# Gated DeltaNet layer, then mLSTM layer, with RMS norms

A Trainium2 kernel in Tile, and a series of changes to it. Each change is traced through the code, then its result is given.

The eight token chunks of `x` stay in SBUF; `prenorm` normalises and transposes them into `h_hi` and `h_lo`, and `proj_t` multiplies weight columns split into high and low parts against these in PSUM. For each of eight heads the gated delta layer prepares decay matrices, inverts a triangular system by 32-wide blocks and merges, and scans eight chunks with a running state `S`; the mLSTM layer follows the same plan with its own gates and without the inversion. `gate_and_out` normalises, gates, projects and adds each chunk's result back into `x`. GpSimd, Vector, Scalar and Tensor engines share the work, with small DRAM tiles used to reshape or broadcast rows. Tile orders every access and hands out the slots of each tag, so a tile waits for its slot until the earlier holder's last access.

## The inputs

The reference program's inputs, by name, type and shape:

~~~text
x: float32 [1, 1024, 1024]
norm_w: float32 [2, 1024]
final_norm_w: float32 [1024]
gdn_w_in: float32 [1, 1024, 6160]
gdn_conv_w: float32 [1, 4, 4096]
gdn_a_log: float32 [1, 8]
gdn_dt_bias: float32 [1, 8]
gdn_norm_w: float32 [1, 256]
gdn_w_out: float32 [1, 2048, 1024]
mlstm_w_in: float32 [1, 1024, 8208]
mlstm_conv_w: float32 [1, 4, 2048]
mlstm_i_bias: float32 [1, 8]
mlstm_f_bias: float32 [1, 8]
mlstm_norm_w: float32 [1, 256]
mlstm_w_out: float32 [1, 2048, 1024]
~~~

## The kernel

This version passes the check below.

~~~python
from contextlib import ExitStack
import concourse.bass as bass
import concourse.tile as tile
from concourse import mybir
from concourse.masks import make_identity
from concourse._compat import with_exitstack
F32 = mybir.dt.float32
F32R = mybir.dt.float32r
BF16 = mybir.dt.bfloat16
AF = mybir.ActivationFunctionType
ALU = mybir.AluOpType
AX = mybir.AxisListType
PSUM = bass.MemoryType.PSUM
P = 128
T = 1024
D = 1024
NT = T // P
KT = D // P
H = 8
DK = 128
DV = 256
ET = DV // P
QK = H * DK
DI = H * DV
EPS = 1e-6
NEG = -1e30
BLK = 32
NB = P // BLK
DIAG = BLK * P + BLK
HT = 4
TH = HT * P
@with_exitstack
def hybrid_kernel(ctx, tc, x_in, norm_w, final_norm_w, gdn_w_in, gdn_conv_w, gdn_a_log, gdn_dt_bias, gdn_norm_w,
                  gdn_w_out, mlstm_w_in, mlstm_conv_w, mlstm_i_bias, mlstm_f_bias, mlstm_norm_w, mlstm_w_out, out):
    nc = tc.nc
    mm = nc.tensor.matmul
    V, A, G = nc.vector, nc.scalar, nc.gpsimd
    const = ctx.enter_context(tc.tile_pool(name="const", bufs=1))
    big = ctx.enter_context(tc.tile_pool(name="big", bufs=1))
    wp = ctx.enter_context(tc.tile_pool(name="wp", bufs=2))
    hp = ctx.enter_context(tc.tile_pool(name="hp", bufs=2))
    sp = ctx.enter_context(tc.tile_pool(name="sp", bufs=2))
    dp = ctx.enter_context(tc.tile_pool(name="dp", bufs=1, space=bass.MemoryType.DRAM))
    pw = ctx.enter_context(tc.tile_pool(name="pw", bufs=8, space=PSUM))
    banks = {"p": 2, "b": 2, "c": 2, "d": 2}
    def pwork(name, tag="b"):
        return pw.tile([P, 512], F32, tag=tag, bufs=banks[tag], name=name)
    x = [big.tile([P, D], F32, name=f"x{c}") for c in range(NT)]
    for c in range(NT):
        nc.sync.dma_start(x[c], x_in[0, c * P:(c + 1) * P, :])
        if c == 0:
            nw0 = wp.tile([P, D], F32, tag="wraw", bufs=2, name="nw0")
            nc.sync.dma_start(nw0, norm_w[0].partition_broadcast(P))
    ident = const.tile([P, P], F32, name="ident")
    make_identity(nc, ident)
    ones = const.tile([P, P], F32, name="ones")
    G.memset(ones, 1.0)
    tri = sp.tile([P, P], F32, tag="g", name="tri")
    G.affine_select(tri, ones, pattern=[[1, P]], compare_op=ALU.is_ge, fill=0.0, base=0, channel_multiplier=-1)
    tail = sp.tile([P, P], F32, tag="g", name="tail")
    G.affine_select(tail, ones, pattern=[[-1, P]], compare_op=ALU.is_gt, fill=0.0, base=0, channel_multiplier=1)
    cmask = const.tile([P, P], F32, name="cmask")
    G.memset(cmask, 0.0)
    G.affine_select(cmask, cmask, pattern=[[1, P]], compare_op=ALU.is_ge, fill=NEG, base=0, channel_multiplier=-1)
    def block_mask(name, blocks):
        m = const.tile([P, P], F32, name=name)
        G.memset(m, 0.0)
        for j0, j1, i0, i1 in blocks:
            G.memset(m[:, i0:i1], 1.0)
            for base, step in ((-j0, 1), (j1 - 1, -1)):
                G.affine_select(m[:, i0:i1], m[:, i0:i1], pattern=[[0, i1 - i0]], compare_op=ALU.is_ge, fill=0.0,
                                base=base, channel_multiplier=step)
        return m
    dmask = block_mask("dmask", [(b, b + BLK, b, b + BLK) for b in range(0, P, BLK)])
    lmask = {s: block_mask(f"lmask{s}", [(b, b + s, b + s, b + 2 * s) for b in range(0, P, 2 * s)]) for s in (32, 64)}
    mhalf = const.tile([P, 8], F32, name="mhalf")
    G.memset(mhalf, -0.5)
    phalf = const.tile([P, 8], F32, name="phalf")
    G.memset(phalf, 0.5)
    junk = const.tile([P, 512], BF16, name="junk")
    junk_o = const.tile([P, DV], BF16, name="junk_o")
    def columns(src_rows, n, name):
        rows = sp.tile([n, P], F32, tag="w", name=f"{name}_rows")
        nc.scalar.dma_start(rows, src_rows)
        ps = pwork(f"{name}_ps")
        nc.tensor.transpose(ps[:, :n], rows, ident[:n, :n])
        cols = const.tile([P, n], F32, name=name)
        V.tensor_copy(cols, ps[:, :n])
        return cols
    gcw = columns(gdn_conv_w[0].rearrange("t (c p) -> (t c) p", p=P), 4 * 32, "gcw")
    mcw = columns(mlstm_conv_w[0].rearrange("t (c p) -> (t c) p", p=P), 4 * 16, "mcw")
    gnw = columns(gdn_norm_w[0].rearrange("(e p) -> e p", p=P), ET, "gnw")
    mnw = columns(mlstm_norm_w[0].rearrange("(e p) -> e p", p=P), ET, "mnw")
    alog = const.tile([P, H], F32, name="alog")
    nc.scalar.dma_start(alog, gdn_a_log[0].partition_broadcast(P))
    dtb = const.tile([P, H], F32, name="dtb")
    nc.scalar.dma_start(dtb, gdn_dt_bias[0].partition_broadcast(P))
    ibias = const.tile([P, H], F32, name="ibias")
    nc.scalar.dma_start(ibias, mlstm_i_bias[0].partition_broadcast(P))
    fbias = const.tile([P, H], F32, name="fbias")
    nc.scalar.dma_start(fbias, mlstm_f_bias[0].partition_broadcast(P))
    h_hi = big.tile([P, KT, T], F32R, name="h_hi")
    h_lo = big.tile([P, KT, T], F32R, name="h_lo")
    def rstd_of(c, name):
        s2 = sp.tile([P, 2], F32, tag="s2", bufs=4, name=f"{name}_s2")
        ss = sp.tile([P, 1], F32, tag="ss", bufs=8, name=f"{name}_ss")
        for i in range(2):
            A.activation(junk, x[c][:, i * 512:(i + 1) * 512], AF.Square, accum_out=s2[:, i:i + 1])
        V.tensor_tensor(ss, s2[:, 0:1], s2[:, 1:2], ALU.add)
        V.tensor_scalar(ss, ss, 1.0 / D, EPS, ALU.mult, ALU.add)
        G.tensor_tensor(ss, ss, mhalf[:, :1], ALU.pow)
        return ss
    def load_row(src, name):
        t = wp.tile([P, D], F32, tag="wraw", bufs=2, name=name)
        nc.sync.dma_start(t, src.partition_broadcast(P))
        return t
    def prenorm(layer, nw):
        for c in range(NT):
            rstd = rstd_of(c, f"n{layer}_{c}")
            dst = slice(c * P, (c + 1) * P)
            for i in range(2):
                ps = pwork(f"hT{layer}_{c}_{i}", "p").rearrange("p (k t) -> p k t", k=4)
                hn = hp.tile([P, 512], F32, tag="acc", bufs=3, name=f"hn{layer}_{c}_{i}")
                s = slice(i * 512, (i + 1) * 512)
                V.scalar_tensor_tensor(hn, x[c][:, s], rstd, nw[:, s], ALU.mult, ALU.mult)
                for k in range(4):
                    nc.tensor.transpose(ps[:, k, :], hn[:, k * P:(k + 1) * P], ident)
                ks = slice(i * 4, i * 4 + 4)
                A.copy(h_hi[:, ks, dst], ps)
                V.tensor_tensor(h_lo[:, ks, dst], ps, h_hi.bitcast(F32)[:, ks, dst], ALU.subtract)
    def load_w(src, shape, name):
        raw = wp.tile(shape, F32, tag="wraw", bufs=2, name=f"{name}_raw")
        nc.sync.dma_start(raw, src)
        return raw
    def split(raw, name):
        shape = list(raw.shape)
        hi = wp.tile(shape, F32R, tag="ws_hi", bufs=3, name=f"{name}_hi")
        lo = wp.tile(shape, F32R, tag="ws_lo", bufs=3, name=f"{name}_lo")
        A.copy(hi, raw)
        G.tensor_tensor(lo, raw, hi.bitcast(F32), ALU.subtract)
        return hi, lo
    def proj_t(w, c0, n, name):
        shape = [P, KT, n]
        raw = load_w(w[:, c0:c0 + n].rearrange("(k p) n -> p k n", p=P), shape, name)
        parts = [split(raw[:, kh * 4:kh * 4 + 4, :], f"{name}_{kh}") for kh in range(2)]
        res = []
        for half in range(2):
            ps = pwork(f"{name}_ps{half}", "p")
            ts = slice(half * TH, (half + 1) * TH)
            for k in range(KT):
                hi, lo = parts[k // 4]
                for i, (w_, h_) in enumerate(((hi, h_hi), (hi, h_lo), (lo, h_hi))):
                    mm(ps[:n, :], w_[:, k % 4, :], h_[:, k, ts], start=k == 0 and i == 0, stop=k == KT - 1 and i == 2)
            res.append(ps)
        return res
    def conv_silu(pss, cw, ntile, tl, dsts, name):
        col = lambda tap: cw[:, tap * ntile + tl:tap * ntile + tl + 1]
        last = None
        for half, (ps, dst) in enumerate(zip(pss, dsts)):
            A.activation(dst, ps, AF.Copy, scale=col(3))
            if half == 0:
                last = sp.tile([P, 3], F32, tag="last", bufs=3, name=f"{name}_last")
                V.tensor_copy(last, ps[:, TH - 3:])
            for d in (1, 2, 3):
                V.scalar_tensor_tensor(dst[:, d:], ps[:, :TH - d], col(3 - d), dst[:, d:], ALU.mult, ALU.add)
                if half:
                    V.scalar_tensor_tensor(dst[:, :d], last[:, 3 - d:], col(3 - d), dst[:, :d], ALU.mult, ALU.add)
            A.activation(dst, dst, AF.Silu)
    def conv_qk(w, cw, ntile, h, st, name):
        for nm, c0, tl in (("k", QK + h * DK, H + h), ("q", h * DK, h)):
            ps = proj_t(w, c0, P, f"{name}{nm}{h}")
            st[nm] = [hp.tile([P, TH], F32, tag=nm, bufs=3, name=f"{name}{nm}T{h}_{half}") for half in range(2)]
            conv_silu(ps, cw, ntile, tl, st[nm], f"{name}{nm}{h}")
    def load_wout(w, h, nw, name):
        res = []
        for e in range(ET):
            r0 = h * DV + e * P
            raw = load_w(w[r0:r0 + P, :], [P, D], f"{name}_{e}")
            hi = wp.tile([P, D], F32R, tag=f"wo_hi{e}", bufs=1, name=f"{name}_hi{e}")
            lo = wp.tile([P, D], F32R, tag=f"wo_lo{e}", bufs=1, name=f"{name}_lo{e}")
            A.activation(hi, raw, AF.Copy, scale=nw[:, e:e + 1])
            V.scalar_tensor_tensor(lo, raw, nw[:, e:e + 1], hi.bitcast(F32), ALU.mult, ALU.subtract)
            res.append((hi, lo))
        return res
    def gate_and_out(o_ps, r, gate, wo, c, name):
        g = sp.tile([P, DV], F32, tag="g", name=f"{name}_g")
        A.activation(g, o_ps[:, :DV], AF.Copy, scale=r)
        gp = pwork(f"{name}_gp", "d")
        for e in range(ET):
            nc.tensor.transpose(gp[:, e * P:(e + 1) * P], g[:, e * P:(e + 1) * P], ident)
        g3 = g.rearrange("p (e t) -> p e t", e=ET)
        V.tensor_tensor(g3, gp[:, :DV].rearrange("p (e t) -> p e t", e=ET), gate[c // HT][:, :, c % HT * P:(c % HT + 1) * P], ALU.mult)
        ghi = sp.tile([P, ET, P], F32R, tag="ghi", name=f"{name}_ghi")
        glo = sp.tile([P, ET, P], F32R, tag="glo", name=f"{name}_glo")
        A.copy(ghi, g3)
        V.tensor_tensor(glo, g3, ghi.bitcast(F32), ALU.subtract)
        for s in range(0, D, 512):
            ps = pwork(f"{name}_out{s}", "d")
            n = 0
            for e in range(ET):
                hi, lo = wo[e]
                for a, b in ((ghi, hi), (ghi, lo), (glo, hi)):
                    mm(ps, a[:, e, :], b[:, s:s + 512], start=n == 0, stop=n == 3 * ET - 1)
                    n += 1
            V.tensor_tensor(x[c][:, s:s + 512], x[c][:, s:s + 512], ps, ALU.add)
    def rms_factor(o_ps, extra, name):
        r = sp.tile([P, 1], F32, tag="r", bufs=4, name=f"{name}_r")
        A.activation(junk_o, o_ps[:, :DV], AF.Square, accum_out=r)
        V.scalar_tensor_tensor(r, r, 1.0 / DV, extra, ALU.mult, ALU.add)
        G.tensor_tensor(r, r, mhalf[:, :1], ALU.pow)
        return r
    def log1p_exp_neg_abs(t, name):
        z, s, s2, p = (sp.tile([P, H * NT], F32, tag=t, bufs=1, name=f"{name}_{t}") for t in ("t", "xs", "sqr", "pr"))
        V.scalar_tensor_tensor(z, t, -1.0, t, ALU.mult, ALU.max)
        A.activation(z, z, AF.Exp, scale=-1.0)
        V.tensor_scalar(s, z, 2.0, None, ALU.add)
        V.reciprocal(s, s)
        V.tensor_tensor(s, s, z, ALU.mult)
        V.tensor_tensor(s2, s, s, ALU.mult)
        V.tensor_scalar(p, s2, 1.0 / 17, None, ALU.mult)
        for n in (15, 13, 11, 9, 7, 5, 3):
            V.scalar_tensor_tensor(p, p, 1.0 / n, s2, ALU.add, ALU.mult)
        V.scalar_tensor_tensor(p, p, 1.0, s, ALU.add, ALU.mult)
        V.tensor_scalar(p, p, 2.0, None, ALU.mult)
        return p
    hc = lambda t: t.rearrange("p (h c) -> p h c", c=NT)
    prenorm(0, nw0)
    GA = 2 * QK + 2 * DI
    def gate_columns(w, c0, name):
        n = 2 * H
        raw = load_w(w[:, c0:c0 + n].rearrange("(k p) n -> p k n", p=P), [P, KT, n], name)
        wg = sp.tile([P, KT, 2 * n], F32R, tag="nd", bufs=1, name=f"{name}_w")
        A.copy(wg[:, :, :n], raw)
        V.tensor_tensor(wg[:, :, n:], raw, wg.bitcast(F32)[:, :, :n], ALU.subtract)
        gt_ps = pwork(f"{name}_t")
        for half in range(2):
            ps = pwork(f"{name}_ps{half}", "p")
            for k in range(KT):
                for i, h_ in enumerate((h_hi, h_lo)):
                    mm(ps[:2 * n, :], wg[:, k, :], h_[:, k, half * TH:(half + 1) * TH], start=k == 0 and i == 0,
                       stop=k == KT - 1 and i == 1)
            row = hp.tile([2 * n, TH], F32, tag="acc", bufs=3, name=f"{name}_row{half}")
            A.copy(row, ps[:2 * n, :])
            for c in range(HT):
                c_ = (half * HT + c) * 2 * n
                nc.tensor.transpose(gt_ps[:, c_:c_ + 2 * n], row[:, c * P:(c + 1) * P], ident[:2 * n, :2 * n])
        parts = gt_ps[:, :NT * 2 * n].rearrange("p (c n) -> p n c", c=NT)
        res = sp.tile([P, n, NT], F32, tag="td", bufs=1, name=f"{name}_c")
        V.tensor_copy(res, parts[:, :n, :])
        V.tensor_tensor(res, res, parts[:, n:, :], ALU.add)
        return res
    NG = H * NT
    gt = gate_columns(gdn_w_in[0], GA, "ggate")
    gk = lambda name: const.tile([P, H * NT], F32, name=name)
    a_t, beta = gk("a_t"), gk("beta")
    V.tensor_tensor(hc(a_t), gt[:, :H, :], dtb.unsqueeze(2).to_broadcast([P, H, NT]), ALU.add)
    A.activation(hc(beta), gt[:, H:, :], AF.Exp, scale=-1.0)
    V.tensor_scalar(beta, beta, 1.0, None, ALU.add)
    V.reciprocal(beta, beta)
    lp = log1p_exp_neg_abs(a_t, "sp")
    V.scalar_tensor_tensor(a_t, a_t, 0.0, lp, ALU.max, ALU.add)
    A.activation(alog, alog, AF.Exp)
    V.scalar_tensor_tensor(hc(a_t), hc(a_t), -1.0, alog.unsqueeze(2).to_broadcast([P, H, NT]), ALU.mult, ALU.mult)
    gcs, nlam, ekd, dec = gk("gcs"), gk("nlam"), gk("ekd"), gk("dec")
    cum = pwork("cum")
    mm(cum[:, :NG], tri, a_t, start=True, stop=True)
    mm(cum[:, NG:2 * NG], tail, a_t, start=True, stop=True)
    mm(cum[:, 2 * NG:3 * NG], ones, a_t, start=True, stop=True)
    V.tensor_copy(gcs, cum[:, :NG])
    A.activation(nlam, cum[:, :NG], AF.Exp)
    V.tensor_scalar(nlam, nlam, -1.0, None, ALU.mult)
    A.activation(ekd, cum[:, NG:2 * NG], AF.Exp)
    A.activation(dec, cum[:, 2 * NG:3 * NG], AF.Exp)
    gr_ps = pwork("gr_ps")
    nc.tensor.transpose(gr_ps[:NG, :P], gcs, ident)
    gr_sb = sp.tile([NG, P], F32, tag="rr", bufs=1, name="gr_sb")
    V.tensor_copy(gr_sb, gr_ps[:NG, :P])
    g_dram = dp.tile([H, T], F32, name="g_dram")
    nc.sync.dma_start(g_dram.rearrange("h (c t) -> (h c) t", t=P), gr_sb)
    def to_tokens(t, v, e, name):
        vp = pwork(name)
        for c in range(HT):
            nc.tensor.transpose(vp[:, c * P:(c + 1) * P], t[:, c * P:(c + 1) * P], ident)
        A.copy(v[:, :, e * P:(e + 1) * P], vp.rearrange("p (c d) -> p c d", c=HT))
    def gdn_v(h, st):
        st["v"] = [hp.tile([P, HT, DV], F32, tag="v", bufs=2, name=f"gv{h}_h{half}") for half in range(2)]
        for e in range(ET):
            ps = proj_t(gdn_w_in[0], 2 * QK + h * DV + e * P, P, f"gv{h}_{e}")
            t = [hp.tile([P, TH], F32, tag="acc", bufs=3, name=f"gvT{h}_{e}_{half}") for half in range(2)]
            conv_silu(ps, gcw, 32, 2 * H + 2 * h + e, t, f"gv{h}_{e}")
            for half in range(2):
                to_tokens(t[half], st["v"][half], e, f"gvp{h}_{e}_{half}")
        for half, v in enumerate(st["v"]):
            V.tensor_tensor(v, v, st["irk"][:, half * HT:half * HT + HT].unsqueeze(2).to_broadcast([P, HT, DV]),
                            ALU.mult)
    def gdn_z(h, st):
        st["gate"] = [hp.tile([P, ET, TH], F32, tag="gate", bufs=3, name=f"gz{h}_{half}") for half in range(2)]
        for e in range(ET):
            ps = proj_t(gdn_w_in[0], 2 * QK + DI + h * DV + e * P, P, f"gzp{h}_{e}")
            for half in range(2):
                A.activation(st["gate"][half][:, e, :], ps[half], AF.Silu)
    def gdn_prepare(h, st):
        sk = sp.tile([P, NT], F32, tag="sk", name=f"sk{h}")
        sq = sp.tile([P, NT], F32, tag="sq", name=f"sq{h}")
        b = sp.tile([P, NT], F32, tag="b", name=f"b{h}")
        irk = sp.tile([P, NT], F32, tag="irk", name=f"irk{h}")
        eq = sp.tile([P, NT], F32, tag="eq", name=f"eq{h}")
        nb = sp.tile([P, NT], F32, tag="nb", name=f"nb{h}")
        st.update(b=b, eq=eq, irk=irk, kd=[], at=[], nt=[], tt=[])
        nd = sp.tile([NB * NT, BLK, BLK], F32, tag="nd", bufs=1, name=f"nd{h}")
        for half in range(2):
            q, k = st["q"][half], st["k"][half]
            g0 = h * NT + half * HT
            hs, gs = slice(half * HT, half * HT + HT), slice(g0, g0 + HT)
            for nm, t, s in (("k", k, sk), ("q", q, sq)):
                tp = pwork(f"tp{nm}{h}_{half}")
                for c in range(HT):
                    nc.tensor.transpose(tp[:, c * P:(c + 1) * P], t[:, c * P:(c + 1) * P], ident)
                junk = sp.tile([P, TH], F32, tag="sqr", bufs=1, name=f"sqr{nm}{h}_{half}")
                A.activation(junk, tp, AF.Square)
                V.tensor_reduce(s[:, hs], junk.rearrange("p (c d) -> p c d", c=HT), AX.X, ALU.add)
                if nm == "k":
                    kd = hp.tile([P, HT, P], F32, tag="kd", bufs=2, name=f"kd{h}_{half}")
                    V.tensor_tensor(kd, tp.rearrange("p (c d) -> p c d", c=HT),
                                    ekd[:, gs].unsqueeze(2).to_broadcast([P, HT, P]), ALU.mult)
                    st["kd"].append(kd)
            V.tensor_scalar(sk[:, hs], sk[:, hs], EPS, None, ALU.add)
            V.reciprocal(b[:, hs], sk[:, hs])
            V.tensor_tensor(b[:, hs], b[:, hs], beta[:, gs], ALU.mult)
            V.tensor_scalar(nb[:, hs], b[:, hs], -1.0, None, ALU.mult)
            G.tensor_tensor(irk[:, hs], sk[:, hs], phalf[:, :HT], ALU.pow)
            V.tensor_scalar(eq[:, hs], sq[:, hs], 1e-6, EPS * DK, ALU.add, ALU.mult)
            grow_b = hp.tile([P, TH], F32, tag="rowb", bufs=1, name=f"growb{h}_{half}")
            nc.sync.dma_start(grow_b, g_dram[h, half * TH:(half + 1) * TH].partition_broadcast(P))
            at = hp.tile([P, HT, P], F32, tag="at", bufs=3, name=f"at{h}_{half}")
            nt = hp.tile([P, HT, P], F32, tag="nt", bufs=2, name=f"nt{h}_{half}")
            for c in range(HT):
                V.scalar_tensor_tensor(at[:, c, :], grow_b[:, c * P:(c + 1) * P], gcs[:, g0 + c:g0 + c + 1],
                                       cmask, ALU.subtract, ALU.min)
            A.activation(at, at, AF.Exp)
            for c2 in range(0, HT, 2):
                gq = pwork(f"gq{h}_{half}_{c2}").rearrange("p (c n i) -> p c n i", c=2, n=2)
                for c in range(2):
                    s_ = slice((c2 + c) * P, (c2 + c + 1) * P)
                    mm(gq[:, c, 0, :], k[:, s_], k[:, s_], start=True, stop=True)
                    mm(gq[:, c, 1, :], k[:, s_], q[:, s_], start=True, stop=True)
                for c in range(2):
                    cc = c2 + c
                    V.scalar_tensor_tensor(nt[:, cc, :], gq[:, c, 0, :], nb[:, half * HT + cc:half * HT + cc + 1],
                                           at[:, cc, :], ALU.mult, ALU.mult)
                V.tensor_tensor(at[:, c2:c2 + 2, :], gq[:, :, 1, :], at[:, c2:c2 + 2, :], ALU.mult)
            st["at"].append(at)
            st["nt"].append(nt)
            nt_dram = dp.tile([HT, NB * DIAG], F32, tag="nt", bufs=2, name=f"nt_dram{h}_{half}")
            nc.sync.dma_start(nt_dram[:, :P * P].rearrange("c (p i) -> p c i", i=P), nt)
            diag = nt_dram.rearrange("c (b r) -> c b r", r=DIAG)[:, :, :BLK * P]
            diag = diag.rearrange("c b (j i) -> c b j i", i=P)[:, :, :, :BLK]
            for c in range(HT):
                p0 = (half * HT + c) * NB
                nc.sync.dma_start(nd[p0:p0 + NB], diag[c])
            A.activation(grow_b, grow_b, AF.Exp)
            G.tensor_tensor(q, q, grow_b, ALU.mult)
        for j in range(1, BLK - 1):
            n = BLK - 1 - j
            pr = sp.tile([NB * NT, BLK * BLK // 4], F32, tag="pr", bufs=1, name=f"pr{h}_{j}")
            pr = pr[:, :j * n].rearrange("p (c r) -> p c r", c=j)
            G.tensor_tensor(pr, nd[:, :j, j:j + 1].to_broadcast([NB * NT, j, n]),
                            nd[:, j:j + 1, j + 1:].to_broadcast([NB * NT, j, n]), ALU.mult)
            G.tensor_tensor(nd[:, :j, j + 1:], nd[:, :j, j + 1:], pr, ALU.add)
        G.memset(nd.rearrange("p c r -> p (c r)")[:, ::BLK + 1], 1.0)
        st["tb"] = dp.tile([2, HT, P, BLK], F32, tag="tb", bufs=2, name=f"tb_dram{h}")
        nc.sync.dma_start(st["tb"].rearrange("h c (b j) i -> (h c b) (j i)", j=BLK), nd.rearrange("p c r -> p (c r)"))
    def gdn_merge(h, st):
        for half in range(2):
            nt = st["nt"][half]
            td = sp.tile([P, HT, BLK], F32, tag="td", bufs=1, name=f"td{h}_{half}")
            nc.sync.dma_start(td, st["tb"][half].rearrange("c p i -> p c i"))
            tt = hp.tile([P, HT, P], F32, tag="tt", bufs=2, name=f"tt{h}_{half}")
            V.tensor_tensor(tt.rearrange("p c (b i) -> p c b i", i=BLK),
                            td.unsqueeze(2).to_broadcast([P, HT, NB, BLK]),
                            dmask.rearrange("p (b i) -> p b i", i=BLK).unsqueeze(1).to_broadcast([P, HT, NB, BLK]),
                            ALU.mult)
            t_ = sp.tile([P, HT, P], F32, tag="t", bufs=1, name=f"t{h}_{half}")
            V.transpose(t_, tt)
            def minus_m_t(s):
                mt = sp.tile([P, HT, P], F32, tag="sqr", bufs=1, name=f"mt{h}_{half}_{s}")
                V.tensor_tensor(mt, nt, lmask[s].unsqueeze(1).to_broadcast([P, HT, P]), ALU.mult)
                xp = pwork(f"xp{h}_{half}_{s}").rearrange("p (c i) -> p c i", c=HT)
                for c in range(HT):
                    mm(xp[:, c, :], mt[:, c, :], t_[:, c, :], start=True, stop=True)
                return xp
            xp = minus_m_t(32)
            xs = sp.tile([P, HT, P], F32, tag="xs", bufs=1, name=f"xs{h}_{half}")
            A.copy(xs, xp)
            yp = pwork(f"yp{h}_{half}").rearrange("p (c i) -> p c i", c=HT)
            yt = pwork(f"yt{h}_{half}").rearrange("p (c i) -> p c i", c=HT)
            for c in range(HT):
                mm(yp[:, c, :], tt[:, c, :], xs[:, c, :], start=True, stop=True)
            for c in range(HT):
                mm(yt[:, c, :], xs[:, c, :], tt[:, c, :], start=True, stop=True)
            V.tensor_tensor(t_, t_, yp, ALU.add)
            V.tensor_tensor(tt, tt, yt, ALU.add)
            xp = minus_m_t(64)
            xs = sp.tile([P, HT, 64], F32, tag="xs", bufs=1, name=f"xl{h}_{half}")
            A.copy(xs, xp[:, :, :64])
            yt = pwork(f"yl{h}_{half}").rearrange("p (c i) -> p c i", c=HT)
            for c in range(HT):
                mm(yt[:64, c, :64], xs[:, c, :], tt[:, c, 64:], start=True, stop=True)
            A.copy(tt[:64, :, 64:], yt[:64, :, :64])
            st["tt"].append(tt)
    def gdn_scan(h, st, wo):
        S = None
        for c in range(NT):
            half, cc = divmod(c, HT)
            q, k = st["q"][half], st["k"][half]
            s_ = slice(cc * P, (cc + 1) * P)
            col = lambda t: t[:, h * NT + c:h * NT + c + 1]
            v = st["v"][half][:, cc, :]
            if S is None:
                rr = v
            else:
                ks = pwork(f"ks{h}_{c}", "c")
                mm(ks[:, :DV], k[:, s_], S, start=True, stop=True)
                rr = sp.tile([P, DV], F32, tag="rr", bufs=1, name=f"rr{h}_{c}")
                V.scalar_tensor_tensor(rr, ks[:, :DV], col(nlam), v, ALU.mult, ALU.add)
            yp = pwork(f"y{h}_{c}", "c")
            mm(yp[:, :DV], st["tt"][half][:, cc, :], rr, start=True, stop=True)
            w = sp.tile([P, DV], F32, tag="w", name=f"w{h}_{c}")
            A.activation(w, yp[:, :DV], AF.Copy, scale=st["b"][:, c:c + 1])
            Sn = None
            if c < NT - 1:
                spn = pwork(f"sn{h}_{c}", "c")
                mm(spn[:, :DV], st["kd"][half][:, cc, :], w, start=True, stop=True)
                Sn = sp.tile([P, DV + 1], F32, tag="S", name=f"S{h}_{c}")[:, :DV]
                if S is None:
                    V.tensor_copy(Sn, spn[:, :DV])
                else:
                    V.scalar_tensor_tensor(Sn, S, col(dec), spn[:, :DV], ALU.mult, ALU.add)
            op = pwork(f"o{h}_{c}", "c")
            if S is not None:
                mm(op[:, :DV], q[:, s_], S, start=True, stop=False)
            mm(op[:, :DV], st["at"][half][:, cc, :], w, start=S is None, stop=True)
            S = Sn
            r = rms_factor(op, st["eq"][:, c:c + 1], f"g{h}_{c}")
            gate_and_out(op, r, st["gate"], wo, c, f"go{h}_{c}")
    def gdn_head(h):
        st = {}
        conv_qk(gdn_w_in[0], gcw, 32, h, st, "g")
        gdn_prepare(h, st)
        gdn_v(h, st)
        gdn_merge(h, st)
        gdn_z(h, st)
        return st
    st = gdn_head(0)
    for h in range(H):
        wo = load_wout(gdn_w_out[0], h, gnw, f"gwo{h}")
        gdn_scan(h, st, wo)
        if h < H - 1:
            st = gdn_head(h + 1)
    prenorm(1, load_row(norm_w[1], "nw1"))
    MG = 2 * QK + 3 * DI
    w1 = mlstm_w_in[0]
    mt_ = gate_columns(w1, MG, "mgate")
    ig, lf = gk("ig"), gk("lf")
    V.tensor_tensor(hc(ig), mt_[:, :H, :], ibias.unsqueeze(2).to_broadcast([P, H, NT]), ALU.add)
    V.tensor_tensor(hc(lf), mt_[:, H:, :], fbias.unsqueeze(2).to_broadcast([P, H, NT]), ALU.add)
    lp = log1p_exp_neg_abs(lf, "ls")
    V.scalar_tensor_tensor(lf, lf, 0.0, lp, ALU.min, ALU.subtract)
    rp = pwork("rp")
    nc.tensor.transpose(rp[:NG, :P], ig, ident)
    nc.tensor.transpose(rp[:NG, P:2 * P], lf, ident)
    igr, lfr, b_r, m_r, mx = (sp.tile([NG, P], F32, tag=t, bufs=n, name=f"row{i}") for i, (t, n) in
                              enumerate((("w", 2), ("w", 2), ("g", 2), ("g", 2), ("rr", 1))))
    V.tensor_copy(igr, rp[:NG, :P])
    V.tensor_copy(lfr, rp[:NG, P:2 * P])
    V.tensor_tensor_scan(b_r, ones[:NG, :], lfr, 0.0, ALU.mult, ALU.add)
    V.tensor_tensor_scan(m_r, lfr, igr, NEG, ALU.add, ALU.max)
    ep = pwork("ep")
    nc.tensor.transpose(ep[:1, :NG], b_r[:, P - 1:P], ident[:NG, :NG])
    nc.tensor.transpose(ep[:1, NG:2 * NG], m_r[:, P - 1:P], ident[:NG, :NG])
    er = hp.tile([1, 2 * NG], F32, tag="acc", bufs=3, name="er")
    V.tensor_copy(er, ep[:1, :2 * NG])
    me = sp.tile([1, NG], F32, tag="me", bufs=1, name="me")
    G.memset(me, 0.0)
    for h in range(H):
        o = h * NT
        V.tensor_tensor_scan(me[:, o + 1:o + NT], er[:, o:o + NT - 1], er[:, NG + o:NG + o + NT - 1], 0.0, ALU.add,
                             ALU.max)
    mc = pwork("mc")
    nc.tensor.transpose(mc[:NG, :1], me, ident[:1, :1])
    mp = sp.tile([NG, 1], F32, tag="mp", bufs=1, name="mp")
    V.tensor_copy(mp, mc[:NG, :1])
    V.scalar_tensor_tensor(m_r, b_r, mp, m_r, ALU.add, ALU.max)
    V.tensor_tensor(igr, igr, b_r, ALU.subtract)
    V.tensor_tensor(b_r, b_r, m_r, ALU.subtract)
    A.activation(lfr, b_r, AF.Exp, bias=mp)
    A.activation(mx, igr, AF.Exp, bias=b_r[:, P - 1:P])
    A.activation(m_r, m_r, AF.Exp, scale=-1.0)
    m_dram = dp.tile([2, NG, P], F32, name="m_dram")
    nc.sync.dma_start(m_dram[0], b_r)
    nc.sync.dma_start(m_dram[1], lfr)
    mrow = m_dram.rearrange("n (h c) t -> n h (c t)", c=NT)
    alpha, wkey, em = gk("alpha"), gk("wkey"), gk("em")
    for src, dst, scale in ((igr, alpha, 1.0), (mx, wkey, DK ** -0.5), (m_r, em, 1.0)):
        tp = pwork(f"cols_{dst.name}")
        nc.tensor.transpose(tp[:, :NG], src, ident[:NG, :NG])
        V.tensor_scalar(dst, tp[:, :NG], scale, None, ALU.mult)
    def mlstm_project(h):
        st = {"v": []}
        conv_qk(w1, mcw, 16, h, st, "m")
        for half in range(2):
            va = hp.tile([P, HT, DV + 1], F32, tag="v", bufs=2, name=f"mv{h}_h{half}")
            G.memset(va[:, :, DV:DV + 1], 1.0)
            st["v"].append(va)
        for e in range(ET):
            ps = proj_t(w1, 2 * QK + h * DV + e * P, P, f"mv{h}_{e}")
            for half in range(2):
                t = hp.tile([P, TH], F32, tag="acc", bufs=3, name=f"mvT{h}_{e}_{half}")
                A.copy(t, ps[half])
                to_tokens(t, st["v"][half], e, f"mvp{h}_{e}_{half}")
        return st
    def mlstm_gate(h, st):
        st["gate"] = gate = [hp.tile([P, ET, TH], F32, tag="gate", bufs=3, name=f"mg{h}_{half}") for half in range(2)]
        for e in range(ET):
            ps = proj_t(w1, 2 * QK + DI + h * DV + e * P, P, f"mog{h}_{e}")
            for half in range(2):
                A.activation(gate[half][:, e, :], ps[half], AF.Sigmoid)
            ps = proj_t(w1, 2 * QK + 2 * DI + h * DV + e * P, P, f"mz{h}_{e}")
            for half in range(2):
                sz = hp.tile([P, TH], F32, tag="acc", bufs=3, name=f"msz{h}_{e}_{half}")
                A.activation(sz, ps[half], AF.Silu)
                V.tensor_tensor(gate[half][:, e, :], gate[half][:, e, :], sz, ALU.mult)
    def mlstm_prepare(h, st):
        st.update(kd=[], at=[], int=[])
        for half in range(2):
            q, k = st["q"][half], st["k"][half]
            hs = slice(half * TH, (half + 1) * TH)
            g0 = h * NT + half * HT
            rho_b = hp.tile([P, TH], F32, tag="rowb", bufs=1, name=f"rhob{h}_{half}")
            nc.sync.dma_start(rho_b, mrow[0, h, hs].partition_broadcast(P))
            int_b = hp.tile([P, TH], F32, tag="tt", bufs=2, name=f"intb{h}_{half}")
            nc.sync.dma_start(int_b, mrow[1, h, hs].partition_broadcast(P))
            tp = pwork(f"mtp{h}_{half}")
            for c in range(HT):
                nc.tensor.transpose(tp[:, c * P:(c + 1) * P], k[:, c * P:(c + 1) * P], ident)
            kd = hp.tile([P, HT, P], F32, tag="kd", bufs=2, name=f"mkd{h}_{half}")
            V.tensor_tensor(kd, tp.rearrange("p (c d) -> p c d", c=HT),
                            wkey[:, g0:g0 + HT].unsqueeze(2).to_broadcast([P, HT, P]), ALU.mult)
            at = hp.tile([P, HT, P], F32, tag="at", bufs=3, name=f"mat{h}_{half}")
            for c in range(HT):
                V.scalar_tensor_tensor(at[:, c, :], rho_b[:, c * P:(c + 1) * P], alpha[:, g0 + c:g0 + c + 1], cmask,
                                       ALU.add, ALU.min)
            A.activation(at, at, AF.Exp)
            gp_ = pwork(f"mg{h}_{half}").rearrange("p (c i) -> p c i", c=HT)
            for c in range(HT):
                s_ = slice(c * P, (c + 1) * P)
                mm(gp_[:, c, :], k[:, s_], q[:, s_], start=True, stop=True)
            V.scalar_tensor_tensor(at, gp_, DK ** -0.5, at, ALU.mult, ALU.mult)
            V.tensor_tensor(q, q, int_b, ALU.mult)
            st["kd"].append(kd)
            st["at"].append(at)
            st["int"].append(int_b)
    def mlstm_scan(h, st, wo):
        S = None
        for c in range(NT):
            half, cc = divmod(c, HT)
            q = st["q"][half]
            s_ = slice(cc * P, (cc + 1) * P)
            va = st["v"][half][:, cc, :]
            op = pwork(f"mo{h}_{c}", "c")
            if S is not None:
                mm(op[:, :DV + 1], q[:, s_], S, start=True, stop=False)
            mm(op[:, :DV + 1], st["at"][half][:, cc, :], va, start=S is None, stop=True)
            if c < NT - 1:
                spn = pwork(f"msn{h}_{c}", "c")
                mm(spn[:, :DV + 1], st["kd"][half][:, cc, :], va, start=True, stop=True)
                Sn = sp.tile([P, DV + 1], F32, tag="S", name=f"mS{h}_{c}")
                if S is None:
                    V.tensor_copy(Sn, spn[:, :DV + 1])
                else:
                    last = (cc + 1) * P
                    V.scalar_tensor_tensor(Sn, S, st["int"][half][:, last - 1:last], spn[:, :DV + 1], ALU.mult, ALU.add)
                S = Sn
            den = sp.tile([P, 1], F32, tag="den", bufs=4, name=f"den{h}_{c}")
            nq = sp.tile([P, 1], F32, tag="nq", bufs=4, name=f"nq{h}_{c}")
            V.tensor_copy(nq, op[:, DV:DV + 1])
            V.scalar_tensor_tensor(den, nq, -1.0, nq, ALU.mult, ALU.max)
            V.tensor_tensor(den, den, em[:, h * NT + c:h * NT + c + 1], ALU.max)
            V.scalar_tensor_tensor(den, den, EPS, den, ALU.mult, ALU.mult)
            r = rms_factor(op, den, f"m{h}_{c}")
            gate_and_out(op, r, st["gate"], wo, c, f"mo{h}_{c}")
    st = mlstm_project(0)
    mlstm_prepare(0, st)
    for h in range(H):
        mlstm_gate(h, st)
        wo = load_wout(mlstm_w_out[0], h, mnw, f"mwo{h}")
        mlstm_scan(h, st, wo)
        if h < H - 1:
            st = mlstm_project(h + 1)
            mlstm_prepare(h + 1, st)
    fw = load_row(final_norm_w, "fw")
    for c in range(NT):
        rstd = rstd_of(c, f"f{c}")
        V.scalar_tensor_tensor(x[c], x[c], rstd, fw, ALU.mult, ALU.mult)
        nc.sync.dma_start(out[0, c * P:(c + 1) * P, :], x[c])
_INS = ['x', 'norm_w', 'final_norm_w', 'gdn_w_in', 'gdn_conv_w', 'gdn_a_log', 'gdn_dt_bias', 'gdn_norm_w', 'gdn_w_out',
        'mlstm_w_in', 'mlstm_conv_w', 'mlstm_i_bias', 'mlstm_f_bias', 'mlstm_norm_w', 'mlstm_w_out']
_OUTS = [((1, T, D), 'float32')]
def kernel(**inputs):
    import numpy as _np
    import concourse.bacc as _bacc
    from concourse.bass_utils import run_bass_kernel_spmd as _run
    nc = _bacc.Bacc("TRN2", target_bir_lowering=False, num_devices=1, dynamic_dma_scratch_size=1024)
    arrays, args = {}, []
    for name in _INS:
        a = _np.ascontiguousarray(inputs[name])
        arrays[f"in_{name}_dram"] = a
        args.append(nc.dram_tensor(f"in_{name}_dram", a.shape, mybir.dt.from_np(a.dtype), kind="ExternalInput").ap())
    for i, (shape, dtype) in enumerate(_OUTS):
        dt = mybir.dt.from_np(_np.dtype(dtype))
        args.append(nc.dram_tensor(f"out_{i}_dram", shape, dt, kind="ExternalOutput").ap())
    with tile.TileContext(nc, schedule_with_timeline_sim=True) as tc:
        hybrid_kernel(tc, *args)
    r = _run(nc, [arrays], core_ids=[0])
    return r.results[0]["out_0_dram"]
~~~

## The check

Each version is built for the chip and then run in the instruction-level simulator with its race detector on. The run must end, and the outputs must be finite and agree with the reference within bounds. A version can fail by a data race (a PSUM bank conflict among them), a semaphore race, a deadlock, NaN or inf, wrong values, a read of memory that it has not written, or a refusal by the build. The simulator fills memory that was never written with NaN and refuses most reads of bytes that still belong to an earlier tile. Tile gives a tile its slot at its first write; tiles of one tag take their slots in the order in which the code first writes them, while other ready work may be reordered; a deadlock over slots is found when the kernel is built.

## Change 1, to the kernel above

~~~diff
--- before.py
+++ after.py
@@ -55,9 +55,9 @@
     make_identity(nc, ident)
     ones = const.tile([P, P], F32, name="ones")
     G.memset(ones, 1.0)
-    tri = sp.tile([P, P], F32, tag="g", name="tri")
+    tri = sp.tile([P, P], F32, tag="sqr", bufs=1, name="tri")
     G.affine_select(tri, ones, pattern=[[1, P]], compare_op=ALU.is_ge, fill=0.0, base=0, channel_multiplier=-1)
-    tail = sp.tile([P, P], F32, tag="g", name="tail")
+    tail = sp.tile([P, P], F32, tag="xs", bufs=1, name="tail")
     G.affine_select(tail, ones, pattern=[[-1, P]], compare_op=ALU.is_gt, fill=0.0, base=0, channel_multiplier=1)
     cmask = const.tile([P, P], F32, name="cmask")
     G.memset(cmask, 0.0)
@@ -175,11 +175,14 @@
         res = []
         for e in range(ET):
             r0 = h * DV + e * P
-            raw = load_w(w[r0:r0 + P, :], [P, D], f"{name}_{e}")
             hi = wp.tile([P, D], F32R, tag=f"wo_hi{e}", bufs=1, name=f"{name}_hi{e}")
             lo = wp.tile([P, D], F32R, tag=f"wo_lo{e}", bufs=1, name=f"{name}_lo{e}")
-            A.activation(hi, raw, AF.Copy, scale=nw[:, e:e + 1])
-            V.scalar_tensor_tensor(lo, raw, nw[:, e:e + 1], hi.bitcast(F32), ALU.mult, ALU.subtract)
+            for s in range(0, D, 512):
+                raw = wp.tile([P, 512], F32, tag="woraw", bufs=2, name=f"{name}_{e}_{s}")
+                nc.sync.dma_start(raw, w[r0:r0 + P, s:s + 512])
+                A.activation(hi[:, s:s + 512], raw, AF.Copy, scale=nw[:, e:e + 1])
+                V.scalar_tensor_tensor(lo[:, s:s + 512], raw, nw[:, e:e + 1], hi.bitcast(F32)[:, s:s + 512], ALU.mult,
+                                       ALU.subtract)
             res.append((hi, lo))
         return res
     def gate_and_out(o_ps, r, gate, wo, c, name):
@@ -291,10 +294,10 @@
             for half in range(2):
                 to_tokens(t[half], st["v"][half], e, f"gvp{h}_{e}_{half}")
         for half, v in enumerate(st["v"]):
-            V.tensor_tensor(v, v, st["irk"][:, half * HT:half * HT + HT].unsqueeze(2).to_broadcast([P, HT, DV]),
+            G.tensor_tensor(v, v, st["irk"][:, half * HT:half * HT + HT].unsqueeze(2).to_broadcast([P, HT, DV]),
                             ALU.mult)
     def gdn_z(h, st):
-        st["gate"] = [hp.tile([P, ET, TH], F32, tag="gate", bufs=3, name=f"gz{h}_{half}") for half in range(2)]
+        st["gate"] = [hp.tile([P, ET, TH], F32, tag="gate", bufs=2, name=f"gz{h}_{half}") for half in range(2)]
         for e in range(ET):
             ps = proj_t(gdn_w_in[0], 2 * QK + DI + h * DV + e * P, P, f"gzp{h}_{e}")
             for half in range(2):
@@ -520,7 +523,7 @@
                 to_tokens(t, st["v"][half], e, f"mvp{h}_{e}_{half}")
         return st
     def mlstm_gate(h, st):
-        st["gate"] = gate = [hp.tile([P, ET, TH], F32, tag="gate", bufs=3, name=f"mg{h}_{half}") for half in range(2)]
+        st["gate"] = gate = [hp.tile([P, ET, TH], F32, tag="gate", bufs=2, name=f"mg{h}_{half}") for half in range(2)]
         for e in range(ET):
             ps = proj_t(w1, 2 * QK + DI + h * DV + e * P, P, f"mog{h}_{e}")
             for half in range(2):
~~~

The change moves `tri` and `tail` to the single-slot tags `sqr` and `xs`, streams the `load_wout` weights through half-width `woraw` tiles, puts the `v` scaling on GpSimd and cuts `gate` to two slots. Two things are to be checked: whether each `gate` tile is released before its slot's next first write, and whether `tri` and `tail` can be released before the next `sqr` and `xs` tiles must be written.

`gdn_z` fills two `gate` tiles per head. `gate_and_out` reads `gate[c // HT]`, so half 0 is last read at chunk 3 and half 1 at chunk 7. `gdn_head(h + 1)` follows `gdn_scan(h, st, wo)`, and the scan takes PSUM tags "c" and "d", never the "p" banks of a waiting projection. `mlstm_gate` likewise follows the previous scan. Two `gate` slots close no circle.

`tail` holds the one `xs` slot from setup until `mm(cum[:, NG:2 * NG], tail, a_t, start=True, stop=True)` reads it. That matmul needs `a_t`, which `V.scalar_tensor_tensor(a_t, a_t, 0.0, lp, ALU.max, ALU.add)` builds from `lp`. `lp` is the `p` of `log1p_exp_neg_abs`, computed from `s`. The tile `s` has tag `xs`, bufs=1, and its first write is `V.tensor_scalar(s, z, 2.0, None, ALU.add)`.

So `s` waits for `tail`, `tail` for `cum`, `cum` for `a_t`, `a_t` for `lp`, and `lp` for `s`: one slot, already held, and a deadlock. `s2` meets the same circle with `tri` on `sqr`, but it is computed from `s`, so `xs` stops first.

Verdict: it deadlocks.

Result: the version deadlocked.

~~~text
DeadlockException: Deadlock detected!
Tile gwo1_1_0_2382 (needed by I-2383, InstDMACopy from kernel.py::182) is waiting for a slot of tag 'woraw' of pool 'wp' (bufs=2); all of that tag's slots are held by gwo1_0_0_2372, gwo1_0_512_2376.
Tile gwo1_hi0_2370 (needed by I-2374, InstActivation from kernel.py::183) is waiting for a slot of tag 'wo_hi0' of pool 'wp' (bufs=1); all of that tag's slots are held by gwo0_hi0_1239.
Tile sp_xs_438 (needed by I-443, InstTensorScalarPtr from kernel.py::219) is waiting for a slot of tag 'xs' of pool 'sp' (bufs=1); all of that tag's slots are held by tail_102.
Tile gvT0_1_1_999 (needed by I-1007, InstActivation from kernel.py::160) is waiting for a slot of tag 'acc' of pool 'hp' (bufs=3); all of that tag's slots are held by gvT0_0_0_909, gvT0_0_1_910, gvT0_1_0_998.
[cut]
~~~

## Change 2, to the kernel above

~~~diff
--- before.py
+++ after.py
@@ -384,7 +384,7 @@
             V.transpose(t_, tt)
             def minus_m_t(s):
                 mt = sp.tile([P, HT, P], F32, tag="sqr", bufs=1, name=f"mt{h}_{half}_{s}")
-                V.tensor_tensor(mt, nt, lmask[s].unsqueeze(1).to_broadcast([P, HT, P]), ALU.mult)
+                G.tensor_tensor(mt, nt, lmask[s].unsqueeze(1).to_broadcast([P, HT, P]), ALU.mult)
                 xp = pwork(f"xp{h}_{half}_{s}").rearrange("p (c i) -> p c i", c=HT)
                 for c in range(HT):
                     mm(xp[:, c, :], mt[:, c, :], t_[:, c, :], start=True, stop=True)
~~~

The change moves the multiplication of `nt` by `lmask[s]` in `minus_m_t` from the Vector engine to GpSimd. Two things are to be checked: whether every operand of that multiplication lies in memory that GpSimd can access, and whether the single `sqr` slot holding `mt` stays ordered between the GpSimd write, the matmuls into `xp` and the next `mt`.

`nt` comes from pool `hp`, `lmask[s]` from `const` and `mt` from `sp`; all three pools are SBUF. The PSUM page of the Trainium skill bars GpSimd from PSUM, and here PSUM appears only in `xp`, which matmuls write. The product is elementwise: partition p of `mt` comes from partition p of `nt` and of `lmask[s]`, so no Q7 core reads another core's partitions. The mask is 0 or 1 in F32, so the values are the same. GpSimd can therefore do this multiplication.

Tag `sqr` has one slot. The first `mt` is read by four matmuls into `xp`, which also need `t_` from `V.transpose(t_, tt)`; neither `t_` nor `tt` uses `sqr`. Once those four have read it, the slot is free for the `mt` of `minus_m_t(64)`. That tile's matmuls need the `t_` updated through `xs` and `yp`, which lie downstream of the first `xp`.

Each holder's readers thus wait only on earlier work. Tile orders the GpSimd write, the matmul reads and the next write, so the slot passes along without a circle.

Verdict: it passes the check.

Result: the version passed the check.

## Change 3, to the kernel above

~~~diff
--- before.py
+++ after.py
@@ -55,9 +55,9 @@
     make_identity(nc, ident)
     ones = const.tile([P, P], F32, name="ones")
     G.memset(ones, 1.0)
-    tri = sp.tile([P, P], F32, tag="g", name="tri")
+    tri = sp.tile([P, P], F32, tag="sqr", bufs=1, name="tri")
     G.affine_select(tri, ones, pattern=[[1, P]], compare_op=ALU.is_ge, fill=0.0, base=0, channel_multiplier=-1)
-    tail = sp.tile([P, P], F32, tag="g", name="tail")
+    tail = sp.tile([P, P], F32, tag="xs", bufs=1, name="tail")
     G.affine_select(tail, ones, pattern=[[-1, P]], compare_op=ALU.is_gt, fill=0.0, base=0, channel_multiplier=1)
     cmask = const.tile([P, P], F32, name="cmask")
     G.memset(cmask, 0.0)
@@ -78,7 +78,6 @@
     phalf = const.tile([P, 8], F32, name="phalf")
     G.memset(phalf, 0.5)
     junk = const.tile([P, 512], BF16, name="junk")
-    junk_o = const.tile([P, DV], BF16, name="junk_o")
     def columns(src_rows, n, name):
         rows = sp.tile([n, P], F32, tag="w", name=f"{name}_rows")
         nc.scalar.dma_start(rows, src_rows)
@@ -137,7 +136,7 @@
         hi = wp.tile(shape, F32R, tag="ws_hi", bufs=3, name=f"{name}_hi")
         lo = wp.tile(shape, F32R, tag="ws_lo", bufs=3, name=f"{name}_lo")
         A.copy(hi, raw)
-        G.tensor_tensor(lo, raw, hi.bitcast(F32), ALU.subtract)
+        V.tensor_tensor(lo, raw, hi.bitcast(F32), ALU.subtract)
         return hi, lo
     def proj_t(w, c0, n, name):
         shape = [P, KT, n]
@@ -189,7 +188,7 @@
         for e in range(ET):
             nc.tensor.transpose(gp[:, e * P:(e + 1) * P], g[:, e * P:(e + 1) * P], ident)
         g3 = g.rearrange("p (e t) -> p e t", e=ET)
-        V.tensor_tensor(g3, gp[:, :DV].rearrange("p (e t) -> p e t", e=ET), gate[c // HT][:, :, c % HT * P:(c % HT + 1) * P], ALU.mult)
+        V.tensor_tensor(g3, gp[:, :DV].rearrange("p (e t) -> p e t", e=ET), gate[:, :, c * P:(c + 1) * P], ALU.mult)
         ghi = sp.tile([P, ET, P], F32R, tag="ghi", name=f"{name}_ghi")
         glo = sp.tile([P, ET, P], F32R, tag="glo", name=f"{name}_glo")
         A.copy(ghi, g3)
@@ -205,12 +204,13 @@
             V.tensor_tensor(x[c][:, s:s + 512], x[c][:, s:s + 512], ps, ALU.add)
     def rms_factor(o_ps, extra, name):
         r = sp.tile([P, 1], F32, tag="r", bufs=4, name=f"{name}_r")
-        A.activation(junk_o, o_ps[:, :DV], AF.Square, accum_out=r)
+        A.activation(junk[:, :DV], o_ps[:, :DV], AF.Square, accum_out=r)
         V.scalar_tensor_tensor(r, r, 1.0 / DV, extra, ALU.mult, ALU.add)
         G.tensor_tensor(r, r, mhalf[:, :1], ALU.pow)
         return r
     def log1p_exp_neg_abs(t, name):
-        z, s, s2, p = (sp.tile([P, H * NT], F32, tag=t, bufs=1, name=f"{name}_{t}") for t in ("t", "xs", "sqr", "pr"))
+        mk = lambda s: sp.tile([P, H * NT], F32, tag=f"lp_{s}", bufs=1, name=f"{name}_{s}")
+        z, s, s2, p = mk("z"), mk("s"), mk("s2"), mk("p")
         V.scalar_tensor_tensor(z, t, -1.0, t, ALU.mult, ALU.max)
         A.activation(z, z, AF.Exp, scale=-1.0)
         V.tensor_scalar(s, z, 2.0, None, ALU.add)
@@ -229,7 +229,7 @@
     def gate_columns(w, c0, name):
         n = 2 * H
         raw = load_w(w[:, c0:c0 + n].rearrange("(k p) n -> p k n", p=P), [P, KT, n], name)
-        wg = sp.tile([P, KT, 2 * n], F32R, tag="nd", bufs=1, name=f"{name}_w")
+        wg = sp.tile([P, KT, 2 * n], F32R, tag="wg", bufs=1, name=f"{name}_w")
         A.copy(wg[:, :, :n], raw)
         V.tensor_tensor(wg[:, :, n:], raw, wg.bitcast(F32)[:, :, :n], ALU.subtract)
         gt_ps = pwork(f"{name}_t")
@@ -245,7 +245,7 @@
                 c_ = (half * HT + c) * 2 * n
                 nc.tensor.transpose(gt_ps[:, c_:c_ + 2 * n], row[:, c * P:(c + 1) * P], ident[:2 * n, :2 * n])
         parts = gt_ps[:, :NT * 2 * n].rearrange("p (c n) -> p n c", c=NT)
-        res = sp.tile([P, n, NT], F32, tag="td", bufs=1, name=f"{name}_c")
+        res = sp.tile([P, n, NT], F32, tag="gcols", bufs=1, name=f"{name}_c")
         V.tensor_copy(res, parts[:, :n, :])
         V.tensor_tensor(res, res, parts[:, n:, :], ALU.add)
         return res
@@ -294,11 +294,11 @@
             V.tensor_tensor(v, v, st["irk"][:, half * HT:half * HT + HT].unsqueeze(2).to_broadcast([P, HT, DV]),
                             ALU.mult)
     def gdn_z(h, st):
-        st["gate"] = [hp.tile([P, ET, TH], F32, tag="gate", bufs=3, name=f"gz{h}_{half}") for half in range(2)]
+        st["gate"] = hp.tile([P, ET, T], F32, tag="gate", bufs=1, name=f"gz{h}")
         for e in range(ET):
             ps = proj_t(gdn_w_in[0], 2 * QK + DI + h * DV + e * P, P, f"gzp{h}_{e}")
             for half in range(2):
-                A.activation(st["gate"][half][:, e, :], ps[half], AF.Silu)
+                A.activation(st["gate"][:, e, half * TH:(half + 1) * TH], ps[half], AF.Silu)
     def gdn_prepare(h, st):
         sk = sp.tile([P, NT], F32, tag="sk", name=f"sk{h}")
         sq = sp.tile([P, NT], F32, tag="sq", name=f"sq{h}")
@@ -359,7 +359,7 @@
                 p0 = (half * HT + c) * NB
                 nc.sync.dma_start(nd[p0:p0 + NB], diag[c])
             A.activation(grow_b, grow_b, AF.Exp)
-            G.tensor_tensor(q, q, grow_b, ALU.mult)
+            V.tensor_tensor(q, q, grow_b, ALU.mult)
         for j in range(1, BLK - 1):
             n = BLK - 1 - j
             pr = sp.tile([NB * NT, BLK * BLK // 4], F32, tag="pr", bufs=1, name=f"pr{h}_{j}")
@@ -520,16 +520,18 @@
                 to_tokens(t, st["v"][half], e, f"mvp{h}_{e}_{half}")
         return st
     def mlstm_gate(h, st):
-        st["gate"] = gate = [hp.tile([P, ET, TH], F32, tag="gate", bufs=3, name=f"mg{h}_{half}") for half in range(2)]
+        gate = hp.tile([P, ET, T], F32, tag="gate", bufs=1, name=f"mg{h}")
+        st["gate"] = gate
         for e in range(ET):
             ps = proj_t(w1, 2 * QK + DI + h * DV + e * P, P, f"mog{h}_{e}")
             for half in range(2):
-                A.activation(gate[half][:, e, :], ps[half], AF.Sigmoid)
+                A.activation(gate[:, e, half * TH:(half + 1) * TH], ps[half], AF.Sigmoid)
             ps = proj_t(w1, 2 * QK + 2 * DI + h * DV + e * P, P, f"mz{h}_{e}")
             for half in range(2):
+                hs = slice(half * TH, (half + 1) * TH)
                 sz = hp.tile([P, TH], F32, tag="acc", bufs=3, name=f"msz{h}_{e}_{half}")
                 A.activation(sz, ps[half], AF.Silu)
-                V.tensor_tensor(gate[half][:, e, :], gate[half][:, e, :], sz, ALU.mult)
+                V.tensor_tensor(gate[:, e, hs], gate[:, e, hs], sz, ALU.mult)
     def mlstm_prepare(h, st):
         st.update(kd=[], at=[], int=[])
         for half in range(2):
~~~

The change retags `tri`, `tail` and the gate-setup temporaries, merges the `gate` halves into one single-slot tile, drops `junk_o` for `junk`, and moves two GpSimd operations to the Vector engine. Two things are to be checked: whether `tri` and `tail` can be released before the next `sqr` and `xs` tiles must be written, and whether `gate` is indexed consistently and released before the next head writes it.

`log1p_exp_neg_abs` now takes tags `lp_z`, `lp_s`, `lp_s2` and `lp_p`, and `gate_columns` takes `wg` and `gcols`. Everything that leads to `a_t` therefore runs without an `sqr` or `xs` slot. The `cum` matmuls read `tri` and `tail` and free them; the next `sqr` tile is `junk` in `gdn_prepare(0, st)` and the next `xs` tile is in `gdn_merge(0, st)`. `cum` waits on neither, so both masks are released.

`gate` is `[P, ET, T]`. The writers use columns `half * TH:(half + 1) * TH` and `gate_and_out` reads `c * P:(c + 1) * P` for c = 0 to 7, which names the same 1024 tokens. Its last reader is chunk 7 of the scan, placed before the next head's write; the scan uses PSUM tags "c" and "d", not the "p" banks of the waiting projection. The single slot is handed over.

New `sp` tags add 1024 + 1024 + 512 bytes per partition, while `gate` falls from 12 KiB to 8. `junk[:, :DV]` is only a discarded output, 256 of 512 columns. The two operations moved to the Vector engine read and write SBUF tiles that start at partition 0.

Verdict: it passes the check.

Result: the version passed the check.

## Change 4, on top of change 3

~~~diff
--- before.py
+++ after.py
@@ -229,7 +229,7 @@
     def gate_columns(w, c0, name):
         n = 2 * H
         raw = load_w(w[:, c0:c0 + n].rearrange("(k p) n -> p k n", p=P), [P, KT, n], name)
-        wg = sp.tile([P, KT, 2 * n], F32R, tag="wg", bufs=1, name=f"{name}_w")
+        wg = sp.tile([P, KT, 2 * n], F32R, tag="nd", bufs=1, name=f"{name}_w")
         A.copy(wg[:, :, :n], raw)
         V.tensor_tensor(wg[:, :, n:], raw, wg.bitcast(F32)[:, :, :n], ALU.subtract)
         gt_ps = pwork(f"{name}_t")
~~~

The change places the `wg` tile of `gate_columns` in the single-slot tag `nd`, shared with the `nd` tile of `gdn_prepare`, instead of its own tag `wg`. Two things are to be checked: whether the first `wg` is released by its matmuls before `nd` of head 0 needs the slot, and whether the last `nd` is released by its store to `st["tb"]` before the second `wg` is written.

The first `wg` is written by `A.copy(wg[:, :, :n], raw)` and the Vector subtraction, then read by 2 × 8 × 2 = 32 matmuls into `ps`. Those matmuls need `h_hi`, `h_lo` and "p" banks, and nothing of `gdn_prepare`. The first write of head 0's `nd` is `nc.sync.dma_start(nd[p0:p0 + NB], diag[c])`, whose data passes through `gcs` and so comes after the gate columns. The slot is free once the 32 matmuls have read it, and no circle arises.

Head 7's `nd` is last read by the DMA into `st["tb"]`. The second `wg` comes later in the code, after `prenorm(1, load_row(norm_w[1], "nw1"))`, and its copy waits for that store. The store depends only on work that stands before it in the code, such as head 7's `k` and `nt` and the earlier heads, and the weight tiles of that work took their `wraw` slots before the second `gate_columns` asked for one. The wait therefore ends.

Both tiles use bufs=1. `wg` takes 1 KiB per partition, `nd` 4 KiB, and the slot has the larger size. The two `wg` halves cover all 32 columns, and eight DMAs of 4 partitions fill all 32 of `nd`, so no old bytes are read.

Verdict: it passes the check.

Result: the version passed the check.

## Change 5, to the kernel above

~~~diff
--- before.py
+++ after.py
@@ -55,9 +55,9 @@
     make_identity(nc, ident)
     ones = const.tile([P, P], F32, name="ones")
     G.memset(ones, 1.0)
-    tri = sp.tile([P, P], F32, tag="g", name="tri")
+    tri = sp.tile([P, P], F32, tag="sqr", bufs=1, name="tri")
     G.affine_select(tri, ones, pattern=[[1, P]], compare_op=ALU.is_ge, fill=0.0, base=0, channel_multiplier=-1)
-    tail = sp.tile([P, P], F32, tag="g", name="tail")
+    tail = sp.tile([P, P], F32, tag="xs", bufs=1, name="tail")
     G.affine_select(tail, ones, pattern=[[-1, P]], compare_op=ALU.is_gt, fill=0.0, base=0, channel_multiplier=1)
     cmask = const.tile([P, P], F32, name="cmask")
     G.memset(cmask, 0.0)
~~~

The change moves `tri` and `tail` from the two-slot tag `g` to the single-slot tags `sqr` and `xs`. Two things are to be checked: whether `tri` and `tail` keep their contents until the `cum` matmuls read them, and whether the `xs` and `sqr` tiles of `log1p_exp_neg_abs` can get their slots without waiting on work that depends on its result `lp`.

`tri` is written by `G.affine_select` into the only `sqr` slot and `tail` into the only `xs` slot. Their readers are the first two `cum` matmuls. A slot is not handed on until its tile's last access, so both masks keep their contents until then.

`log1p_exp_neg_abs(a_t, "sp")` runs before `cum` and takes four tiles with tags "t", "xs", "sqr" and "pr". The tile `s` is first written by `V.tensor_scalar(s, z, 2.0, None, ALU.add)` and needs the `xs` slot: one slot, held by `tail`. `tail` is freed by `mm(cum[:, NG:2 * NG], tail, a_t, start=True, stop=True)`. That matmul reads `a_t`, which `V.scalar_tensor_tensor(a_t, a_t, 0.0, lp, ALU.max, ALU.add)` makes from `lp`, and `lp` is the polynomial computed from `s`.

The circle closes: `s` needs the slot of `tail`, `tail` needs `cum`, `cum` needs `a_t`, `a_t` needs `lp`, `lp` needs `s`. `s2` on `sqr` would wait for `tri` in the same way, but it is a square of `s`, so `xs` stops first. The build meets a deadlock over slots.

Verdict: it deadlocks.

Result: the version deadlocked.

~~~text
DeadlockException: Deadlock detected!
Tile sp_xs_438 (needed by I-443, InstTensorScalarPtr from kernel.py::216) is waiting for a slot of tag 'xs' of pool 'sp' (bufs=1); all of that tag's slots are held by tail_102.
Tile gvT0_1_1_999 (needed by I-1007, InstActivation from kernel.py::160) is waiting for a slot of tag 'acc' of pool 'hp' (bufs=3); all of that tag's slots are held by gvT0_0_0_909, gvT0_0_1_910, gvT0_1_0_998.
Tile gzp1_0_raw_2238 (needed by I-2239, InstDMACopy from kernel.py::133) is waiting for a slot of tag 'wraw' of pool 'wp' (bufs=2); all of that tag's slots are held by gv1_0_raw_1972, gv1_1_raw_2061.
Tile gq1_ps0_1689 (needed by I-1690, InstMatmult from kernel.py::153) is waiting for a slot of tag 'p' of pool 'pw' (bufs=2); all of that tag's slots are held by gk1_ps1_1637, gv0_1_ps1_973.
[cut]
~~~
